# A change to a kernel

A Trainium2 kernel in Tile. Each change is traced through the code before it is run; then its result is given, and at the end why.

## The inputs

From the reference program:

~~~python
D_MODEL = 1024
BATCH = 1
SEQ = 512
DEPTH = 2
A_HEADS = 8
HEAD_DIM = 64
A_WIDTH = A_HEADS * HEAD_DIM
IDX_HEADS = 4
IDX_DIM = 64
TOPK_MAX = 256
Q_BLOCK = 128
ATTN_SCALE = HEAD_DIM ** -0.5
IDX_SCALE = (IDX_DIM ** -0.5) * (IDX_HEADS ** -0.5)
ROPE_THETA = 500000.0
ROT_DIM = HEAD_DIM // 4
B_HEADS = 4
B_DK = 32
B_DV = 64
B_KWIDTH = B_HEADS * B_DK
B_VWIDTH = B_HEADS * B_DV
GATE_RANK = 16
GATE_TAU = 16.0
CHUNK = 64
POOL_WINDOWS = (2, 4, 8, 16)
C_GROUPS = 4
C_GROUP_DIM = 64
C_WIDTH = C_GROUPS * C_GROUP_DIM
MIX_WIDTH = A_WIDTH + B_VWIDTH + C_WIDTH
SPLIT_SIZES = (
    A_WIDTH, A_WIDTH, A_WIDTH,
    IDX_HEADS * IDX_DIM, IDX_DIM, IDX_HEADS,
    B_KWIDTH, B_KWIDTH, B_VWIDTH, B_VWIDTH,
    GATE_RANK,
    C_WIDTH,
)
IN_WIDTH = sum(SPLIT_SIZES)
D_FF = 2816
CONV_WIDTH = 3
EPS = 1e-6
DEPTH_2 = 4
CTX_LEN = 256
GRID_W = 64
N_MIXERS = 3
N_SGU_LAYERS = (DEPTH_2 + 2) // 3
N_RWKV_LAYERS = (DEPTH_2 + 1) // 3
N_MLA_LAYERS = DEPTH_2 // 3
RMS_EPS = 1e-6
def setup_inputs(seed=0):
    out = dict(first_inputs(seed))
    for name, value in second_inputs(seed + 1).items():
        if name != "x":
            out[name + "_2"] = value
    return out
def setup_inputs(seed=0):
    import zlib
    import numpy as np
    out = dict(_drawn_inputs(seed))
    spreads = {}
    factors = {'b_gate': 8.0,
     'gla_norm_g': 5.362,
     'conv_b': 6.097,
     'ctx_2': 4.584,
     'c_ctx_2': 2.786,
     'sgu_gain_2': 8.0,
     'sgu_b_s_2': 8.0,
     'rwkv_w_lora1_2': 4.668,
     'rwkv_w_lora2_2': 4.92,
     'rwkv_a0_2': 8.0,
     'rwkv_k_k_2': 8.0,
     'rwkv_k_a_2': 8.0,
     'rwkv_ln_gain_2': 8.0,
     'rwkv_ln_bias_2': 8.0,
     'mla_q_norm_2': 8.0,
     'mla_kv_norm_2': 8.0,
     'mla_w_uq_2': 3.765,
     'mla_qk_gain_q_2': 8.0,
     'mla_qk_gain_k_2': 8.0}
    for name, (base, spread) in spreads.items():
        noise = np.random.default_rng([zlib.crc32(name.encode()), seed]).standard_normal(out[name].shape)
        drawn = base * np.exp(spread * noise) if base else spread * noise
        out[name] = __import__('jax').numpy.asarray(drawn.astype(out[name].dtype))
    for name, factor in factors.items():
        out[name] = (out[name] * factor).astype(out[name].dtype)
    return out
~~~

## The kernel

This version passes the check below. Parts that the changes do not touch are left out, as marked.

~~~python
import math
from contextlib import ExitStack, contextmanager
import numpy as np
import concourse.bass as bass
import concourse.tile as tile
from concourse import mybir
from concourse.masks import make_identity
F32 = mybir.dt.float32
F32R = mybir.dt.float32r
I32 = mybir.dt.int32
U8 = mybir.dt.uint8
AF = mybir.ActivationFunctionType
ALU = mybir.AluOpType
AX = mybir.AxisListType
PSUM = bass.MemoryType.PSUM
D = 1024
KD = D // 128
S = 512
NCH = S // 128
C = 256
NEG = -1.0e30
class Net:
    def __init__(self, ctx, tc, ins):
        self.tc, self.nc, self.I = tc, tc.nc, ins
        nc = self.nc
        self.cp = ctx.enter_context(tc.tile_pool(name="cp", bufs=1))
# ... lines 27 to 29 left out
        self.ident = cp.tile([128, 128], F32, name="ident")
# ... lines 31 to 37 left out
    def weight_pool(self, raw=2, hi=3, lo=3):
        old = self.wp, self.wbufs
        with self.tc.tile_pool(name="wp", bufs=2) as wp:
# ... lines 41 to 55 left out
    def psum(self, na, nb, nw=0, nn=0):
        with ExitStack() as st:
            pool = lambda n, b: st.enter_context(self.tc.tile_pool(name=n, bufs=b, space=PSUM)) if b else None
            self.pa, self.pb, self.pw, self.pn = pool("pa", na), pool("pb", nb), pool("pw", nw), pool("pn", nn)
            yield
    def acc(self, shape=None):
        return self.pa.tile([128, 512], F32, tag="acc", name="acc")
    def wide(self):
        return self.pw.tile([128, 1024], F32, tag="wide", name="wide")
    def narrow(self):
        return self.pn.tile([128, 1024], F32, tag="narrow", name="narrow")
    def aux(self):
        return self.pb.tile([128, 512], F32, tag="aux", name="aux")
    def columns(self, name, parts, pool=None):
# ... lines 70 to 72 left out
        st = self.sp.tile([128, 128], F32, tag="colstage", name="colstage", bufs=1)
        at, where = 0, {}
# ... lines 75 to 78 left out
        ps = self.aux()
# ... lines 80 to 98 left out
        per = 1024 // n
# ... lines 100 to 130 left out
        for _ in range(3):
# ... lines 132 to 135 left out
    def token_rs(self, tiles, width, pool, eps, nt, want_bc=True, tag=""):
# ... lines 137 to 146 left out
        ps = self.aux()
# ... lines 148 to 162 left out
        ps = self.aux()
# ... lines 164 to 169 left out
    st = []
# ... lines 171 to 175 left out
        ps = net.aux()
# ... lines 177 to 200 left out
ROPE_THETA = 500000.0
# ... lines 202 to 211 left out
def rope_tables(net, cp):
    nc = net.nc
    inv = (np.float32(ROPE_THETA) ** (-(np.arange(0, 16, 2, dtype=np.float32)) / np.float32(16))).astype(np.float32)
# ... lines 215 to 246 left out
class Block1:
    def __init__(self, net, cp):
        self.net, self.cp = net, cp
# ... lines 250 to 256 left out
        net, nc, cp = self.net, self.net.nc, self.cp
# ... lines 258 to 292 left out
        I = self.net.I
# ... lines 294 to 300 left out
        net, nc = self.net, self.net.nc
# ... lines 302 to 309 left out
    def layer(self, l, side=None):
        net, tc = self.net, self.net.tc
        P = self.params(l)
        with tc.tile_pool(name=f"h{l}", bufs=1) as hp:
            with tc.tile_pool(name=f"at{l}", bufs=6) as ap:
                self.attention(l, P, hp, ap)
            with tc.tile_pool(name=f"ff{l}", bufs=3) as fp:
                self.ffn(l, P, hp, fp, side(fp) if side else iter(()))
    def attention(self, l, P, hp, ap):
        net, nc, I = self.net, self.net.nc, self.net.I
# ... lines 320 to 325 left out
        ps = net.acc()
# ... lines 327 to 329 left out
        ps = net.aux()
# ... lines 331 to 338 left out
        ps = net.aux()
# ... lines 340 to 422 left out
        def pooled_group():
            for j in range(2):
# ... lines 425 to 432 left out
                cur, oth = u, a
                s0 = ap.tile([128, S], F32, tag="pool", name="pool", bufs=2)
                for st in steps[0]:
                    eng.memset(oth[:, 0:16], 0.0)
                    eng.tensor_tensor(oth[:, 16:], cur[:, 16:], cur[:, 16 - st:16 + S - st], ALU.add)
                    if cur is u:
                        cur, oth = a, tmp(16 + S)
                    else:
                        cur, oth = oth, cur
# ... lines 442 to 460 left out
                nc.vector.scalar_tensor_tensor(b, ps, P["ps"][:, j:j + 1], a.bitcast(F32), ALU.mult, ALU.subtract)
# ... lines 462 to 484 left out
    def softmax_attention(self, ap, qT, kT, v, bias, mix_tile):
        net, nc = self.net, self.net.nc
# ... lines 487 to 502 left out
        def turned(s, sm, pr, i, e):
# ... lines 504 to 508 left out
            pt = net.acc()
# ... lines 510 to 515 left out
        def values(pT, pr, i, e):
            if (i, e) == (0, 0):
                po[pr] = net.aux()
            h = pr * 2 + e
            p0 = 64 * e
            for j in range(i + 1):
                nc.tensor.matmul(po[pr][p0:p0 + 64, i * 128:i * 128 + 128], lhsT=v[:, j, h * 64:h * 64 + 64],
                                 rhs=pT[:, j * 128:j * 128 + 128], start=(j == 0), stop=(j == i))
            if (i, e) == (NCH - 1, 1):
                a, b = mix_tile(pr)
                net.split(a, b, po[pr])
# ... lines 527 to 538 left out
    def gla(self, l, P, ap, tmp, idxT, qb, kb, vb, rb, mix_tile):
        net, nc, I = self.net, self.net.nc, self.net.I
# ... lines 541 to 544 left out
        ps = net.aux()
        nc.tensor.matmul(ps, lhsT=wg[64:80, :], rhs=idxT[64:80, :], start=True, stop=True)
# ... lines 547 to 557 left out
        A = [ap.tile([128, NCH, 128], F32, tag=f"gA{h}", name=f"gA{h}", bufs=1) for h in range(4)]
# ... lines 559 to 601 left out
        ps = net.aux()
# ... lines 603 to 606 left out
        st = None
        o = ap.tile([128, NCH, 256], F32, name="go", bufs=1)
        for c in range(NCH):
# ... lines 610 to 612 left out
            for h in range(4):
                nc.tensor.matmul(po[:, h * 64:h * 64 + 64], lhsT=A[h][:, c, :], rhs=vb[:, c, h * 64:h * 64 + 64],
                                 start=st is None, stop=True, skip_group_check=True)
            nc.scalar.copy(o[:, c, :], po[:, :256])
            if c < NCH - 1:
                pu = net.aux()
                nc.tensor.matmul(pu[:, :256], lhsT=kdt[:, c * 128:c * 128 + 128], rhs=vb[:, c, :], start=True, stop=True)
                sn = ap.tile([128, 256], F32, tag="gst", name="gst", bufs=2)
                nc.vector.tensor_tensor(sn, pu[:, :256], self.sdiag, ALU.mult)
                if st is not None:
# ... lines 623 to 625 left out
        of = o.rearrange("p c (h e) -> p (c h) e", e=64)
# ... lines 627 to 634 left out
        nc.vector.tensor_tensor(of, of, r[:, :, None].to_broadcast([128, 16, 64]), ALU.mult)
        nc.vector.tensor_tensor(o, o, gg[:, None, :].to_broadcast([128, NCH, 256]), ALU.mult)
        yield
        nc.vector.scalar_tensor_tensor(o, rb, 0.5, o, ALU.mult, ALU.mult)
        for j in range(2):
            ps = net.aux()
            for c in range(NCH):
                nc.tensor.transpose(ps[:, c * 128:c * 128 + 128], o[:, c, j * 128:j * 128 + 128], net.ident)
# ... lines 643 to 645 left out
    def ffn(self, l, P, hp, fp, side):
        net, nc, I = self.net, self.net.nc, self.net.I
# ... lines 648 to 652 left out
        for f0, f1 in ((0, 8), (8, 16), (16, NF)):
            g = []
            for f in range(f0, f1):
                ps = net.acc()
# ... lines 657 to 667 left out
                ps = net.acc()
# ... lines 669 to 675 left out
                g.append((g1, g2))
                next(side, None)
                next(side, None)
            for k in range(KD):
                ps = net.acc()
                net.strip([(ps, 0, S)], net.wcols(w_dn[f0 * 128:f1 * 128, k * 128:k * 128 + 128], 128), g)
                nc.vector.tensor_tensor(net.xT[k], net.xT[k], ps, ALU.add)
                next(side, None)
        for _ in side:
            pass
    def final_norm(self):
        net, nc = self.net, self.net.nc
        P = net.columns("fin", [("g", 8, net.I["final_norm_g"].rearrange("(r c) -> r c", c=128))])
        with net.tc.tile_pool(name="fin", bufs=3) as fp:
# ... lines 690 to 695 left out
class Block2:
    def __init__(self, net, cp, dram):
        self.net, self.cp, self.dram = net, cp, dram
        nc, I = net.nc, net.I
# ... lines 700 to 706 left out
        for j, key in enumerate(("c", "cc")):
# ... lines 708 to 711 left out
        nc.vector.tensor_tensor(self.fold, net.ident[:, 0:2], net.ident[:, 32:34], ALU.add)
        nc.vector.tensor_tensor(self.fold, self.fold, net.ident[:, 64:66], ALU.add)
        nc.vector.tensor_tensor(self.fold, self.fold, net.ident[:, 96:98], ALU.add)
# ... lines 715 to 718 left out
    def ada(self, i, pool):
        net, nc = self.net, self.net.nc
        W = net.I["ada_w_2"][i]
        m = self.mod[i] = self.cp.tile([128, 24, 2], F32, name=f"mod{i}")
        for g in range(6):
            ps = net.aux()
# ... lines 725 to 735 left out
            nc.scalar.copy(e, ps)
            yield
            pq = net.aux()
            for j in range(4):
                nc.tensor.matmul(pq[:, j * 2:j * 2 + 2], lhsT=e[:, j * 128:j * 128 + 128], rhs=self.fold, start=True, stop=True)
            nc.vector.tensor_tensor(m[:, g * 4:g * 4 + 4, :], pq[:, 0:8].rearrange("p (a b) -> p a b", b=2),
                                    self.ada_b[:, i * 24 + g * 4:i * 24 + g * 4 + 4, None].to_broadcast([128, 4, 2]), ALU.add)
        nc.vector.tensor_scalar(m[:, 8:16, :], m[:, 8:16, :], 1.0, None, ALU.add)
        yield
    def hidden(self, i, hp, pool, with_ctx):
        net, nc = self.net, self.net.nc
        T = S + (C if with_ctx else 0)
# ... lines 748 to 759 left out
    def both(self, with_ctx):
        a = self.net.acc()
        out = [(a, 0, S)]
        if with_ctx:
            b = self.net.acc()
            out.append((b[:, :C], S, S + C))
        return out
    def residual(self, i, k, outs):
        nc, m = self.net.nc, self.mod[i]
        for (ps, t0, t1), dst, j in zip(outs, (self.net.xT, self.net.cT), (0, 1)):
            nc.vector.scalar_tensor_tensor(dst[k], ps, m[:, 16 + k, j:j + 1], dst[k], ALU.mult, ALU.add)
    def sgu(self, i, j, with_ctx):
        net, nc, I = self.net, self.net.nc, self.net.I
        tc = net.tc
        T = S + (C if with_ctx else 0)
        NT = T // 128
        w_in, w_out = I["sgu_w_in_2"][j], I["sgu_w_out_2"][j]
        with tc.tile_pool(name=f"sg{i}", bufs=5) as sp:
            hT = self.hidden(i, sp, sp, with_ctx)
            wst = sp.tile([128, SGU_G, 128], F32, name="wst", bufs=1)
            for g4 in range(2):
                raw = sp.tile([128, 4, 128], F32, tag="t", name="wsraw")
                nc.sync.dma_start(raw, I["sgu_w_s_2"][j, g4 * 4:g4 * 4 + 4].rearrange("g p q -> p g q"))
                ps = net.aux()
                for g in range(4):
                    nc.tensor.transpose(ps[:, g * 128:g * 128 + 128], raw[:, g, :], net.ident)
                nc.scalar.copy(wst[:, g4 * 4:g4 * 4 + 4, :].rearrange("p g q -> p (g q)"), ps)
# ... lines 787 to 791 left out
            for blk in range(8):
                w = net.wcols(w_in[:, SGU_W + blk * 256:SGU_W + blk * 256 + 256], 256)
                for c in range(NT):
                    ps = net.acc()
# ... lines 796 to 811 left out
            for f2 in range(8):
                sT = []
                for e in range(2):
# ... lines 815 to 819 left out
                    for ps, t0, t1 in outs:
                        u = ub[:, t0:t1]
                        nc.scalar.activation(u, ps[:, :t1 - t0], AF.Gelu_apprx_tanh)
                        us.append(u)
                    mixed = []
                    for t0, t1 in ((0, S), (S, T))[:1 + with_ctx]:
                        ps = net.aux()
# ... lines 827 to 829 left out
                        mixed.append(ps)
# ... lines 831 to 834 left out
                    for (ps, t0, t1), u, mx in zip(outs, us, mixed):
                        n = t1 - t0
                        m1 = sp.tile([128, 512], F32, tag="t", name="m1")
                        nc.vector.scalar_tensor_tensor(m1[:, :n].rearrange("p (c t) -> p c t", t=128), mx[:, :n].rearrange("p (c t) -> p c t", t=128),
                                                       gain[:, ft:ft + 1], bsb[:, f2:f2 + 1, :].to_broadcast([128, n // 128, 128]), ALU.mult, ALU.add)
# ... lines 840 to 845 left out
                    sT.append((a, bl))
# ... lines 847 to 849 left out
                    for k in range(4):
                        outs = self.both(with_ctx)
                        net.strip(outs, wk, sT, c0=k * 128)
                        self.residual(i, k2 * 4 + k, outs)
    def run(self, layers=(0, 1, 2, 3)):
        net = self.net
        for i in layers:
            kind, j = i % 3, i // 3
            if kind == 1:
                rw = Rwkv(self, i)
# ... lines 860 to 866 stand in the diff
                    self.sgu(i, j, i == 0)
            else:
                Mla(self, i).run()
CH = 64
NS = (S + C) // CH
RK_EPS = 64e-5
DEC = -math.exp(-0.5)
def flip(ap, dim):
    a = [list(p) for p in ap.ap]
    st, n = a[dim]
    a[dim] = [-st, n]
    return bass.AP(tensor=ap.tensor, offset=ap.offset + st * (n - 1), ap=a)
def finish(gen):
    while True:
        try:
            next(gen)
        except StopIteration as e:
            return e.value
def INV_ENG(nc):
    return nc.vector
def chain(*gens):
    for g in gens:
        yield from g
def take(gen, n):
    for _ in range(n):
        if next(gen, gen) is gen:
# ... lines 893 to 916 stand in the diff
        self.dp = b2.dram
        T = S + C
        dt = lambda n, *sh: self.dp.tile(list(sh), F32, name="rw_" + n)
        self.d = {n: dt(n, D, T) for n in ("k", "r", "v", "z", "x", "ks", "bonus")}
        self.d["vt"] = dt("vt", 2, T, D)
        self.d["ar"], self.d["bk"] = dt("ar", 2, D, 2 * T), dt("bk", 2, D, 2 * T)
        self.ec = b2.cp.tile([128, KD, NS, 2], F32, name="rw_ec")
    def params(self, pool):
        I = self.net.I
# ... lines 926 to 940 left out
    def head_scale(self, ap, sq, scale, eps, ps, wide):
        net, nc = self.net, self.net.nc
        n = NS // 2
        ps = ps()
        two = self.bones.rearrange("p (e c) -> p e c", c=64)[:, :, 0]
# ... lines 946 to 954 left out
        nc.scalar.copy(rep, r[:, :, None].to_broadcast([128, 2 * n, 64]))
        yield
        w = wide()
        for c in range(n):
            o = w[c // 4][:, c % 4 * 128:c % 4 * 128 + 128] if isinstance(w, tuple) else w[:, c * 128:c * 128 + 128]
            nc.tensor.transpose(o, rep[:, 2 * c:2 * c + 2, :].rearrange("p e v -> p (e v)"), net.ident)
        yield
        return w if isinstance(w, tuple) else w[:, :2 * n * 64]
    def features(self):
        net, nc, I, i, tc = self.net, self.net.nc, self.net.I, self.i, self.net.tc
        b2, T = self.b2, S + C
        with tc.tile_pool(name="rwx", bufs=1) as xp:
# ... lines 967 to 972 left out
            hp = ((net.xT, net.xpad, S, 0), (net.cT, net.cpad, C, S))
            with tc.tile_pool(name="rwh", bufs=3) as ap:
                for j, (src, pad, n, t0) in enumerate(hp):
# ... lines 976 to 983 left out
            with tc.tile_pool(name="rwa", bufs=6) as ap:
# ... lines 985 to 995 left out
                nc.vector.memset(self.reset.rearrange("p (c t) -> p c t", t=CH)[:, :, 0:1], 0.0)
                w_in, l1, al1 = I["rwkv_w_in_2"][0], I["rwkv_w_lora1_2"][0], I["rwkv_a_lora1_2"][0]
                strips = 0
                for name, c in (("hw", 4), ("ha", 5), ("k", 1), ("r", 0), ("v", 2), ("z", 3)):
                    xs = []
                    for k in range(KD):
# ... lines 1002 to 1005 left out
                        for src, _, n, t0 in hp:
                            nc.vector.scalar_tensor_tensor(t[:, t0:t0 + n], xx[k][:, t0:t0 + n], mu, src[k], ALU.mult, ALU.add)
                        nc.scalar.copy(hi, t)
                        (nc.vector if c >= 4 and k % 2 else nc.gpsimd).tensor_tensor(lo, t, hi.bitcast(F32), ALU.subtract)
                        xs.append((hi, lo))
# ... lines 1011 to 1026 left out
    def feature_out(self, name, f, ps):
        net, nc, ap = self.net, self.net.nc, self.ap
        rows = slice(f * 128, f * 128 + 128)
# ... lines 1030 to 1032 left out
        if name == "ha":
            nc.scalar.copy(self.ha, ps)
            return
        st = ap.tile([128, S + C], F32, tag="rst", name="rst", bufs=2)
# ... lines 1037 to 1039 left out
        else:
            nc.scalar.copy(st, ps)
        nc.sync.dma_start(self.d[name][rows, :], st)
        if name == "v":
            for d in range(2):
                src = st
                if d:
                    src = ap.tile([128, S + C], F32, tag="f", name="vflip")
                    nc.gpsimd.tensor_copy(src[:, :S], flip(st[:, :S], 1))
                    nc.gpsimd.tensor_copy(src[:, S:], flip(st[:, S:], 1))
                w = net.narrow()
                for c in range(NS // 2):
                    nc.tensor.transpose(w[:, c * 128:c * 128 + 128], src[:, c * 128:c * 128 + 128], net.ident)
                vt = ap.tile([128, NS // 2, 128], F32, tag="kq", name="vt", bufs=1)
                nc.scalar.copy(vt.rearrange("p c f -> p (c f)"), w[:, :S + C])
                for c0, n, r0 in ((0, 4, C), (4, 2, 0)):
                    nc.sync.dma_start(self.d["vt"][d, r0:r0 + n * 128, rows].rearrange("(c p) f -> p c f", p=128), vt[:, c0:c0 + n, :])
    def operands(self, f):
        net, nc, ap, P = self.net, self.net.nc, self.ap, self.P
        T = S + C
        rows = slice(f * 128, f * 128 + 128)
# ... lines 1061 to 1072 left out
        for dst, h, wl, b0 in ((th, self.hw, w2, 0), (ta, self.ha, a2, 16)):
            for t0, n in ((0, S), (S, C)):
# ... lines 1075 to 1077 left out
                for d in range(2):
                    nc.scalar.activation(dst[d][:, t0:t0 + n], ps[:, 512 * d:512 * d + n], AF.Tanh, scale=0.5, bias=col(self.hb, b0 + d * 8 + f))
        sq = tmp()
        nc.scalar.activation(sq, kt, AF.Square, scale=col(P["kk"], f))
        hs = finish(self.head_scale(ap, sq, 1.0, 1e-12, net.aux, net.narrow))
# ... lines 1083 to 1085 left out
        ch = lambda t: t.rearrange("p (s t) -> p s t", t=CH)
        for d in range(2):
            kd = ap.tile([128, T], F32, tag="kd", name="kd", bufs=2)
            kds.append(kd)
# ... lines 1090 to 1097 left out
            else:
                nc.vector.tensor_tensor_scan(flip(b, 1), self.reset, flip(ld, 1), 0.0, ALU.mult, ALU.add)
            nc.gpsimd.tensor_tensor(ld, b, ld, ALU.subtract)
            ar = ap.tile([128, NS, 2, CH], F32, tag="st_ar", name="st_ar", bufs=1)
            for t0, n, s0 in ((0, S, 4), (S, C, 0)):
                o = ar[:, s0:s0 + n // CH, 1]
                nc.scalar.activation(o if d == 0 else flip(flip(o, 1), 2), ch(b[:, t0:t0 + n]), AF.Exp)
            nc.vector.tensor_copy(self.ec[:, f, :, d], ar[:, :, 1, CH - 1])
            nc.scalar.activation(ld, ld, AF.Exp)
            nc.scalar.activation(b, b, AF.Exp, scale=-1.0)
            bk = ap.tile([128, NS, 2, CH], F32, tag="st_bk", name="st_bk", bufs=1)
            for t0, n, s0 in ((0, S, 4), (S, C, 0)):
                s1 = s0 + n // CH
                i_ = lambda t: ch(t[:, t0:t0 + n])
                o_ = lambda t: t if d == 0 else flip(flip(t, 1), 2)
                nc.vector.tensor_tensor(o_(ar[:, s0:s1, 0]), i_(ld), i_(kq), ALU.mult)
                nc.vector.tensor_tensor(o_(ar[:, s0:s1, 1]), o_(ar[:, s0:s1, 1]), i_(rt), ALU.mult)
                nc.vector.scalar_tensor_tensor(o_(bk[:, s0:s1, 0]), i_(ta[d]), 0.5, i_(b), ALU.mult, ALU.mult)
                nc.gpsimd.tensor_tensor(o_(bk[:, s0:s1, 1]), i_(kd), i_(b), ALU.mult)
            nc.sync.dma_start(self.d["ar"][d, rows, :], ar.rearrange("p s q t -> p (s q t)"))
            r0 = f * 128
            nc.sync.dma_start(self.d["bk"][d, r0:r0 + 64, :], bk[0:64].rearrange("p s q t -> p (s q t)"))
            dst = self.d["bk"][d, r0 + 64:r0 + 128, :].rearrange("p (s q t) -> p s q t", q=2, t=CH)
            for q in range(2):
                nc.sync.dma_start(dst[:, :, 1 - q, :], bk[64:128, :, q, :])
# ... lines 1123 to 1125 left out
    def bonus(self, f):
        net, nc, ap = self.net, self.net.nc, self.ap
        T = S + C
        rows = slice(f * 128, f * 128 + 128)
# ... lines 1130 to 1133 left out
        ps = net.narrow()
# ... lines 1135 to 1138 left out
    def scan(self):
        net, nc, I, tc = self.net, self.net.nc, self.net.I, self.net.tc
        T = S + C
# ... lines 1142 to 1144 left out
        with tc.tile_pool(name="rwk", bufs=1) as kp, tc.tile_pool(name="rwb", bufs=3) as ap, net.weight_pool(1, 1, 1):
            self.kp, self.ap = kp, ap
            P = self.P = self.params(kp)
            self.mask = kp.tile([128, 2, 64], F32, name="rmask")
            nc.gpsimd.memset(self.mask, 1.0)
            for e in range(2):
                for q, op in ((0, ALU.is_gt), (1, ALU.is_ge)):
                    v = self.mask[64 * e:64 * e + 64, q, :]
                    nc.gpsimd.affine_select(v, v, [[1, 64]], op, 0.0, base=0, channel_multiplier=-1)
            self.bones = self.head_blocks(kp, 1.0, "bones")
# ... lines 1155 to 1173 stand in the diff
                pass
    def ahead(self, k, cur):
        for n in range(3 * k + 1, 3 * k + 4):
            while self.groups < n - 1:
# ... lines 1178 to 1208 stand in the diff
            src = v[d, r0:r0 + n * CH, k * 128 + 64 * e:k * 128 + 64 * e + 64].rearrange("(s p) v -> p s v", p=CH)
            self.net.nc.sync.dma_start(dst[:, d], src)
    @staticmethod
    def blocks(t, e, h, g=None):
        p0 = (e * 2 + h) * 24
        return (t[p0:p0 + 24] if g is None else t[p0 + 8 * g:p0 + 8 * g + 8]).rearrange("x j i -> j x i")
    def pairs(self, k, cur):
# ... lines 1216 to 1259 stand in the diff
        A = ap.tile([96, 32, 32], F32, tag="invA", name="invA", bufs=1)
        nc.sync.dma_start(A, cur["md"])
        Tm = ap.tile([96, 32, 32], F32, tag="invT", name="invT", bufs=1)
        eng = nc.gpsimd
        eng.memset(Tm, 0.0)
        eng.memset(bass.AP(tensor=Tm.tensor, offset=Tm.offset, ap=[list(Tm.ap[0]), [33, 32]]), 1.0)
        yield
        for j in range(31):
            n = 31 - j
            pr = ap.tile([96, 256], F32, tag="invP", name="invP", bufs=1)
            pv = pr[:, :n * (j + 1)].rearrange("p (i c) -> p i c", c=j + 1)
            eng.tensor_tensor(pv, A[:, j, j + 1:32][:, :, None].to_broadcast([96, n, j + 1]),
                              Tm[:, j, 0:j + 1][:, None, :].to_broadcast([96, n, j + 1]), ALU.mult)
            eng.tensor_tensor(Tm[:, j + 1:32, 0:j + 1], Tm[:, j + 1:32, 0:j + 1], pv, ALU.subtract)
            yield
        nc.scalar.activation(A, Tm.rearrange("p i c -> p c i"), AF.Copy, scale=-1.0)
        nc.sync.dma_start(mt[0], A)
        nc.sync.dma_start(mt[1], Tm)
        TA = cur["TT"] = ap.tile([128, 3, 2, 4, CH], F32, tag="TT", name="TT", bufs=2)
        T1 = ap.tile([128, 24, 32], F32, tag="T1", name="T1", bufs=1)
        TF = TA.rearrange("p g d s t -> p (g d s) t")
        for e in range(2):
            nc.sync.dma_start(T1[64 * e:64 * e + 32], self.blocks(mt[1], e, 0))
            for h in range(2):
                q = 64 * e + 32 * h
                nc.sync.dma_start(TF[q:q + 32, :, 32 * h:32 * h + 32], self.blocks(mt[0], e, h))
            nc.gpsimd.memset(TF[64 * e + 32:64 * e + 64, :, 0:32], 0.0)
        for _ in range(8):
            yield
        for g in range(3):
            XF = cur["G", g].rearrange("p e d s q t -> p e (d s) q t")
            pw = net.acc()
            for x in range(8):
                for e in range(2):
                    a, bq = slice(64 * e, 64 * e + 32), slice(64 * e + 32, 64 * e + 64)
# ... lines 1295 to 1298 left out
            for e in range(2):
                bq = slice(64 * e + 32, 64 * e + 64)
                nc.scalar.copy(W[bq].rearrange("p a b -> p (a b)"), pw[bq, :256])
            yield
            pz = net.acc()
            for x in range(8):
                for e in range(2):
                    a, bq = slice(64 * e, 64 * e + 32), slice(64 * e + 32, 64 * e + 64)
                    nc.tensor.matmul(pz[a, x * 32:x * 32 + 32], lhsT=W[bq, x, :], rhs=TF[bq, g * 8 + x, 32:64],
                                     start=True, stop=True, tile_position=(64 * e + 32, 64 * e))
            yield
            for e in range(2):
                a = slice(64 * e, 64 * e + 32)
# ... lines 1312 to 1361 stand in the diff
            u3 = pu[:, :128].rearrange("p (d v) -> p d v", v=64)
            ec = self.ec[:, k, s, :, None].to_broadcast([128, 2, 64])
            if st is not None:
                nc.vector.tensor_tensor(sn, u3, st, ALU.add)
                nc.vector.tensor_tensor(sn, sn, ec, ALU.mult)
# ... lines 1367 to 1390 stand in the diff
        yield
        for p, t0, t1 in zip(ps, (0, S), (S, T)):
            nc.vector.tensor_tensor(y[:, t0:t1], y[:, t0:t1], p[:, :t1 - t0], ALU.subtract)
        yield
        sq = ap.tile([128, T], F32, tag="f", name="ysq")
        nc.scalar.activation(sq, y, AF.Square)
        yield
        hs = yield from self.head_scale(ap, sq, 1.0 / 64, RK_EPS, net.acc, lambda: (net.acc(), net.acc()))
        z, bonus = (ap.tile([128, T], F32, tag="f", name="ld_" + n) for n in "zb")
        nc.sync.dma_start(bonus, self.d["bonus"][rows, :])
# ... lines 1401 to 1414 left out
        for f in range(KD):
            if f % 4 == 0:
                hi, lo = net.wtile([(0, net.I["rwkv_w_out_2"][0][rows, f * 128:f * 128 + 512])], 1, 512)
            a, b = net.acc(), net.acc()
            outs = [(a, 0, S), (b[:, :C], S, T)]
# ... lines 1420 to 1425 left out
NT2 = (S + C) // 128
def axial_tables():
    row = np.repeat(np.arange(S // 64, dtype=np.float32), 64)
    colp = np.tile(np.arange(64, dtype=np.float32), S // 64)
    inv = (np.float32(10000.0) ** (-np.arange(16, dtype=np.float32) / np.float32(16))).astype(np.float32)
    ang = np.concatenate([row[:, None] * inv, colp[:, None] * inv], axis=-1).astype(np.float32)
    f = lambda a: np.ascontiguousarray(np.tile(a.T.astype(np.float32), (4, 1)))
    return f(np.cos(ang)), f(np.sin(ang))
class Mla:
    def __init__(self, b2, i):
        self.b2, self.net, self.i = b2, b2.net, i
    def run(self):
        net, nc, I, tc = self.net, self.net.nc, self.net.I, self.net.tc
        i, T = self.i, S + C
# ... lines 1440 to 1442 left out
        with ExitStack() as es:
# ... lines 1444 to 1450 left out
            for j, n in enumerate(("mla_qk_gain_q_2", "mla_qk_gain_k_2")):
# ... lines 1452 to 1456 left out
            for b in range(4):
                src = b ^ 1
                nc.vector.tensor_scalar(perm[:, 32 * b:32 * b + 32], net.ident[:, 32 * src:32 * src + 32], -1.0 if b % 2 == 0 else 1.0, None, ALU.mult)
# ... lines 1460 to 1467 left out
            with net.psum(6, 2), tc.tile_pool(name="mla1", bufs=3) as ap:
                hT = self.b2.hidden(i, ap, ap, True)
                raw = [ap.tile([128, T], F32, name=f"ckr{k}", bufs=1) for k in range(2)]
                for k in range(2):
                    outs = self.b2.both(True)
                    net.strip(outs, net.wcols(w_in[:, 768 + k * 128:896 + k * 128], 128), hT)
                    for ps, t0, t1 in outs:
                        nc.scalar.copy(raw[k][:, t0:t1], ps[:, :t1 - t0])
# ... lines 1476 to 1482 left out
                ps = net.aux()
# ... lines 1484 to 1487 left out
                ps = net.aux()
                for c in range(NT2):
                    nc.tensor.transpose(ps[:, c * 64:c * 64 + 64], kr[:, c * 128:c * 128 + 128], net.ident[0:64, 0:64])
                nc.scalar.copy(krt.rearrange("p c d -> p (c d)"), ps[:, :NT2 * 64])
                self.normed(raw, ckv, cols["kvn"], 256, ((0, NCH), (NCH, 2)), ap)
                rawq = [ap.tile([128, S], F32, name=f"cqr{k}", bufs=1) for k in range(6)]
                for k in range(6):
                    ps = net.acc()
                    net.strip([(ps, 0, S)], net.wcols(w_in[:, k * 128:k * 128 + 128], 128), hT)
                    nc.scalar.copy(rawq[k], ps)
                for h in range(MH):
                    ps = net.acc()
# ... lines 1500 to 1506 left out
            with net.psum(2, 2, 2), tc.tile_pool(name="mla2", bufs=2) as ap:
                self.heads(ap, cq, ckv, krt, kr2, zd, gr, gn, perm)
    def normed(self, raw, out, gain, width, parts, pool):
        net, nc = self.net, self.net.nc
        for c0, nt in parts:
            t0, t1 = c0 * 128, (c0 + nt) * 128
            rs, bc = net.token_rs([r[:, t0:t1] for r in raw], width, pool, EPS, nt, tag="m")
            for k, r in enumerate(raw):
                nc.vector.scalar_tensor_tensor(r[:, t0:t1], r[:, t0:t1], gain[:, k:k + 1], bc, ALU.mult, ALU.mult)
                net.split(out[k][0][:, t0:t1], out[k][1][:, t0:t1], r[:, t0:t1])
    def rotate(self, perm, src, dst, pool, p):
        net, nc = self.net, self.net.nc
        ps = net.aux()
# ... lines 1520 to 1522 left out
        nc.vector.tensor_tensor(dst, src, self.cos[:p], ALU.mult)
        nc.vector.tensor_tensor(dst, dst, t[:p], ALU.add)
    def heads(self, ap, cq, ckv, krt, kr2, zd, gr, gn, perm):
        net, nc, I, i = self.net, self.net.nc, self.net.I, self.i
        T = S + C
# ... lines 1528 to 1530 left out
        def project(p, os):
            for k2 in range(2):
                hi, lo = net.wtile([(0, w_out[p * 256:p * 256 + 256, k2 * 512:k2 * 512 + 512])], 2, 512)
                for k in range(4):
                    ps = net.acc()
                    net.strip([(ps, 0, S)], r3(hi, lo, 2), os, c0=k * 128)
                    self.b2.residual(i, k2 * 4 + k, [(ps, 0, S)])
        for p in range(MH // 2):
# ... lines 1539 to 1543 left out
            for c in range(NT2):
                ps = net.acc()
# ... lines 1546 to 1551 left out
                nc.scalar.copy(kn[:, c], p4[:, :, 0, :])
            nc.vector.tensor_tensor(k2, k2, kr2[:, :, None].to_broadcast([128, NT2, 2]), ALU.add)
# ... lines 1554 to 1560 left out
            nc.gpsimd.tensor_tensor(krs, krt[:, :, None, :].to_broadcast([128, NT2, 2, 64]), rk[:, :, :, None].to_broadcast([128, NT2, 2, 64]), ALU.mult)
            KT = []
            for e in range(3):
                kh = ap.tile([128, T], F32R, tag=f"KTh{e}", name=f"KTh{e}")
                kl = ap.tile([128, T], F32R, tag=f"KTl{e}", name=f"KTl{e}", bufs=1)
                for t0, t1 in ((0, S), (S, T)):
                    ps = net.aux()
                    for c in range(t0 // 128, t1 // 128):
                        src = kn[:, c, e] if e < 2 else krs[:, c].rearrange("p e d -> p (e d)")
                        nc.tensor.transpose(ps[:, c * 128 - t0:c * 128 - t0 + 128], src, net.ident)
                    net.split(kh[:, t0:t1], kl[:, t0:t1], ps[:, :t1 - t0])
                KT.append((kh, kl))
            qh, sqs = [], []
            for e in range(3):
# ... lines 1575 to 1579 left out
                ps = net.acc()
# ... lines 1581 to 1583 left out
                sqs.append(sq)
                a = ap.tile([128, S], F32R, tag=f"qh{e}", name="qh", bufs=1)
                b = ap.tile([128, S], F32R, tag=f"ql{e}", name="ql", bufs=1)
                qh.append((a, b))
# ... lines 1588 to 1599 left out
                qh.append((a, b))
            ps = net.aux()
            for c in range(NCH):
                ct = slice(c * 128, c * 128 + 128)
                nc.tensor.matmul(ps[:, c * 2:c * 2 + 2], lhsT=sqs[2][:, ct], rhs=self.halves, start=True, stop=False, skip_group_check=True)
                for e in range(2):
                    nc.tensor.matmul(ps[:, c * 2 + e:c * 2 + e + 1], lhsT=sqs[e][:, ct], rhs=net.ones[:, 0:1], start=False, stop=True, skip_group_check=True)
# ... lines 1607 to 1613 left out
            if pending is not None:
                project(*pending)
            os = []
            for e in range(2):
                h64 = slice(64 * e, 64 * e + 64)
                pt = net.acc()
                for c in range(NCH):
                    ct = slice(c * 128, c * 128 + 128)
                    sc = net.wide()
                    for k0, k1, qr in ((0, S, qh[3]), (S, T, qh[2])):
                        o = sc[:, k0:k1]
                        first = True
                        for qq, kk, r in ((qh[e], KT[e], slice(0, 128)), (qr, KT[2], h64)):
                            for a, b in ((0, 0), (0, 1), (1, 0)):
                                nc.tensor.matmul(o, lhsT=qq[a][r, ct], rhs=kk[b][r, k0:k1], start=first,
                                                 stop=r is h64 and (a, b) == (1, 0))
# ... lines 1630 to 1672 left out
def network(tc, *args):
    I = dict(zip(_INS + _CONSTS, args))
    out = args[-1]
    with ExitStack() as ctx:
        net = Net(ctx, tc, I)
        dram = ctx.enter_context(tc.tile_pool(name="dram", bufs=1, space=bass.MemoryType.DRAM))
        cp = ctx.enter_context(tc.tile_pool(name="b2c", bufs=1))
        net.residual_tiles(ctx.enter_context(tc.tile_pool(name="res", bufs=1)))
        with net.psum(4, 4), net.weight_pool(), tc.tile_pool(name="b1c", bufs=1) as b1c:
            with tc.tile_pool(name="ld", bufs=1) as lp:
# ... lines 1683 to 1688 left out
        net.residual_tiles(None, ctx.enter_context(tc.tile_pool(name="resc", bufs=1)))
        with net.psum(6, 2), tc.tile_pool(name="ldc", bufs=1) as lp:
            load_tokens(net, I["ctx_2"][0], 2, net.cT, lp)
        b2.run()
        with net.psum(6, 2), tc.tile_pool(name="st", bufs=1) as lp:
            store_tokens(net, net.xT, NCH, out[0], lp)
def kernel(**inputs):
# ... lines 1696 to 1701 left out
    for name in _INS + _CONSTS:
        a = np.ascontiguousarray(host[name])
        arrays["in_" + name] = a
        args.append(nc.dram_tensor("in_" + name, a.shape, mybir.dt.from_np(a.dtype), kind="ExternalInput").ap())
    args.append(nc.dram_tensor("out_x", (1, S, D), F32, kind="ExternalOutput").ap())
# ... lines 1707 to 1710 left out
~~~

## The check

Each version is built for the chip and then run in the instruction-level simulator with its race detector on. The run must end, and the outputs must be finite and agree with the reference within bounds. A version can fail by a data race, a semaphore race, a deadlock, NaN or inf, wrong values, a read of memory that it has not written, or a refusal by the build. The simulator fills memory that was never written with NaN and refuses most reads of bytes that still belong to an earlier tile. Tile gives a tile its slot at its first write; tiles of one tag take their slots in the order in which the code first writes them, while other ready work may be reordered; a deadlock over slots is found when the kernel is built.

## Change 1, to the kernel above

~~~diff
--- before.py
+++ after.py
@@ -860,7 +860,7 @@
                 with net.weight_pool():
                     with net.psum(0, 2, 2, 1):
                         rw.features()
-                with net.psum(6, 2):
+                with net.psum(4, 4):
                     rw.scan()
             elif kind == 0:
                 with net.weight_pool(), net.psum(6, 2):
@@ -893,24 +893,16 @@
             return
         yield
 def weave(main, n, side):
-    credit = [0.0] * len(side)
-    for _ in main:
-        for j, (g, m) in enumerate(side):
-            credit[j] += m / n
-            while credit[j] >= 1.0:
-                credit[j] -= 1.0
+    done = [0] * len(side)
+    for i, _ in enumerate(main):
+        for j, (g, m, *w) in enumerate(side):
+            f0, f1 = w or (0.0, 1.0)
+            while done[j] < m * min(1.0, ((i + 1) / n - f0) / (f1 - f0)):
+                done[j] += 1
                 next(g, None)
-    for g, m in side:
+    for g, *_ in side:
         for _ in g:
             pass
-def alternate(a, b):
-    live = True
-    while live:
-        live = False
-        for g in (a, b):
-            if next(g, g) is not g:
-                live = True
-                yield
 class Rwkv:
     def __init__(self, b2, i):
         self.b2, self.net, self.i = b2, b2.net, i
@@ -1155,19 +1147,20 @@
             self.bavg = self.head_blocks(kp, 1.0 / 64, "bavg")
             self.groups = 0
             cur = [{} for k in range(KD)]
-            n_pairs = sum(1 for _ in self.pairs(0, cur[0]))
-            n_inv = sum(1 for _ in alternate(self.inverse(0, cur[0]), self.pairs(1, cur[1])))
+            finish(self.pairs(0, cur[0]))
+            weave(self.inverse(0, cur[0]), 47, [(self.pairs(1, cur[1]), 31)])
             for _ in self.products(0, 0, cur[0]):
                 pass
             out = None
             for k in range(KD):
                 side = [(self.ahead(k, cur), 36)]
                 if out is not None:
-                    side.append((out, 60))
+                    side += [(take(out, 12), 12, 0.0, 0.3), (out, 8, 0.3, 1.0)]
                 if k + 1 < KD:
-                    side.append((self.inverse(k + 1, cur[k + 1]), n_inv - n_pairs + 4))
+                    inv = self.inverse(k + 1, cur[k + 1])
+                    side += [(take(inv, 33), 33, 0.0, 0.5), (inv, 14, 0.7, 1.0)]
                 if k + 2 < KD:
-                    side.append((self.pairs(k + 2, cur[k + 2]), n_pairs + 4))
+                    side.append((self.pairs(k + 2, cur[k + 2]), 31))
                 weave(self.steps(k, cur[k]), 6 * NS, side)
                 out = self.output(k, cur[k])
             for _ in out:
@@ -1178,31 +1171,28 @@
                 yield
             if n // 3 < KD:
                 yield from self.products(n // 3, n % 3, cur[n // 3])
-    def load_two(self, name, k, g):
-        t = self.ap.tile([128, 2, 4, 2, CH], F32, tag=name, name=name, bufs=2)
-        self.net.nc.sync.dma_start(t.rearrange("p d s q x -> p d (s q x)"),
-                                   self.d[name[:2]][:, k * 128:k * 128 + 128, g * 512:g * 512 + 512].rearrange("d p x -> p d x"))
+    def load_two(self, name, k, g, d, bufs):
+        t = self.ap.tile([128, 4, 2, CH], F32, tag=name, name=name, bufs=bufs)
+        self.net.nc.sync.dma_start(t.rearrange("p s q x -> p (s q x)"), self.d[name[:2]][d, k * 128:k * 128 + 128, g * 512:g * 512 + 512])
         return t
     def products(self, k, g, cur):
         net, nc, ap = self.net, self.net.nc, self.ap
-        bk = self.load_two("bk2", k, g)
-        ar = self.load_two("ar2", k, g)
+        ar = [self.load_two("ar2", k, g, d, 4) for d in range(2)]
         VU = ap.tile([128, 2, 2, 4, CH], F32, tag="VU", name="VU", bufs=2)
         for e in range(2):
             self.load_values(VU[64 * (1 - e):64 * (1 - e) + 64, e], k, e, g * C, 4)
         TK = ap.tile([128, 2, 2, 4, CH], F32, tag="TK", name="TK", bufs=2)
         cur["TK", g], cur["ar", g], cur["VU", g] = TK, ar, VU
-        yield
-        pt = [net.acc(), net.acc()]
-        for d in range(2):
+        bks = [self.load_two("bk2", k, g, d, 2) for d in range(2)]
+        yield
+        for d, bk in enumerate(bks):
+            pt = net.acc()
             for s in range(4):
                 for e in range(2):
-                    c = 256 * d + 64 * s
                     h = slice(64 * e, 64 * e + 64)
-                    nc.tensor.transpose(pt[e][:, c:c + 64], bk[h, d, s].rearrange("p q x -> p (q x)"), net.ident[h, h])
+                    nc.tensor.transpose(pt[:, 256 * e + 64 * s:256 * e + 64 * s + 64], bk[h, s].rearrange("p q x -> p (q x)"), net.ident[h, h])
+            nc.scalar.copy(TK[:, :, d].rearrange("p e s t -> p e (s t)"), pt.rearrange("p (e x) -> p e x", e=2))
             yield
-        for e in range(2):
-            nc.scalar.copy(TK[:, e].rearrange("p d s t -> p (d s t)"), pt[e])
     def load_values(self, dst, k, e, r0, n):
         v = self.d["vt"]
         for d in range(2):
@@ -1216,44 +1206,31 @@
         net, nc, ap = self.net, self.net.nc, self.ap
         hf = [slice(0, 64), slice(64, 128)]
         md = cur["md"] = self.dp.tile([96, 32, 32], F32, tag="rw_md", name="rw_md", bufs=3)
-        nxt = self.load_pairs(k, 0)
-        yield
-        for g in range(3):
-            bk, ar, V = nxt
-            if g < 2:
-                nxt = self.load_pairs(k, g + 1)
-            G = cur["G", g] = ap.tile([128, 2, 2, 4, 2, CH], F32, tag="G", name="G", bufs=6)
-            NV = cur["NV", g] = ap.tile([128, 2, 4, CH], F32, tag="NV", name="NV", bufs=6)
-            for d in range(2):
-                pg = [net.acc(), net.acc()]
-                for s in range(4):
-                    for e, f in ((0, 0), (1, 1), (0, 1), (1, 0)):
-                        nc.tensor.matmul(pg[e][hf[f], 128 * s:128 * s + 128], lhsT=bk[hf[e], d, s, f, :],
-                                         rhs=ar[hf[e], d, s].rearrange("p q x -> p (q x)"), start=True, stop=True)
-                    if s % 2:
-                        yield
-                for e in range(2):
-                    nc.vector.tensor_tensor(G[:, e, d], pg[e].rearrange("p (s q t) -> p s q t", q=2, t=CH),
-                                            self.mask[:, None].to_broadcast([128, 4, 2, CH]), ALU.mult)
+        gd = [(g, d) for g in range(3) for d in range(2)]
+        load = lambda i: (self.load_two("bk1", k, *gd[i], 2), self.load_two("ar1", k, *gd[i], 2))
+        nxt = load(0)
+        yield
+        for i, (g, d) in enumerate(gd):
+            bk, ar = nxt
+            if i < 5:
+                nxt = load(i + 1)
+            if d == 0:
+                G = cur["G", g] = ap.tile([128, 2, 2, 4, 2, CH], F32, tag="G", name="G", bufs=7)
+            pg = [net.acc(), net.acc()]
+            for s in range(4):
+                for e, f in ((0, 0), (1, 1), (0, 1), (1, 0)):
+                    nc.tensor.matmul(pg[e][hf[f], 128 * s:128 * s + 128], lhsT=bk[hf[e], s, f, :],
+                                     rhs=ar[hf[e], s].rearrange("p q x -> p (q x)"), start=True, stop=True)
                 yield
             for e in range(2):
-                for h in range(2):
-                    q = 64 * e + 32 * h
-                    nc.sync.dma_start(self.blocks(md, e, h, g), G[q:q + 32, e].rearrange("p d s q t -> p (d s) q t")[:, :, 0, 32 * h:32 * h + 32])
-            pn = net.acc()
-            for d in range(2):
-                for s in range(4):
-                    for e in range(2):
-                        nc.tensor.matmul(pn[hf[e], 256 * d + 64 * s:256 * d + 64 * s + 64], lhsT=G[hf[1 - e], e, d, s, 0, :],
-                                         rhs=V[hf[1 - e], d, s, :], start=True, stop=True)
-                yield
-            nc.scalar.copy(NV.rearrange("p d s v -> p (d s v)"), pn)
-    def load_pairs(self, k, g):
-        bk, ar = self.load_two("bk1", k, g), self.load_two("ar1", k, g)
-        V = self.ap.tile([128, 2, 4, CH], F32, tag="V1", name="V1", bufs=2)
-        for e in range(2):
-            self.load_values(V[64 * (1 - e):64 * (1 - e) + 64], k, e, g * C, 4)
-        return bk, ar, V
+                nc.vector.tensor_tensor(G[:, e, d], pg[e].rearrange("p (s q t) -> p s q t", q=2, t=CH),
+                                        self.mask[:, None].to_broadcast([128, 4, 2, CH]), ALU.mult)
+            yield
+            if d:
+                for e in range(2):
+                    for h in range(2):
+                        q = 64 * e + 32 * h
+                        nc.sync.dma_start(self.blocks(md, e, h, g), G[q:q + 32, e].rearrange("p d s q t -> p (d s) q t")[:, :, 0, 32 * h:32 * h + 32])
     def inverse(self, k, cur):
         net, nc, ap = self.net, self.net.nc, self.ap
         mt = self.dp.tile([2, 96, 32, 32], F32, tag="rw_mt", name="rw_mt", bufs=2)
@@ -1312,50 +1289,54 @@
                 nc.scalar.activation(TF[a, g * 8:g * 8 + 8, 32:64], pz[a, :256].rearrange("p (x c) -> p x c", c=32), AF.Copy, scale=-1.0)
             yield
     def steps(self, k, cur):
-        cur["y"] = self.ap.tile([128, S + C], F32, tag="yacc", name="yacc", bufs=2)
+        cur["y"] = self.ap.tile([128, 2, S + C], F32, tag="yacc", name="yacc", bufs=2)
+        cur["st"] = None
+        self.values(cur, 0)
         for s in range(NS):
             yield from self.step(k, cur, s)
             if s % 4 == 3:
                 self.groups += 1
+    def values(self, cur, s):
+        G, VU = cur["G", s // 4], cur["VU", s // 4]
+        ps = cur["A", s] = self.net.aux()
+        h = [slice(0, 64), slice(64, 128)]
+        for d in range(2):
+            for e in range(2):
+                self.net.nc.tensor.matmul(ps[h[e], d * 64:d * 64 + 64], lhsT=G[h[1 - e], e, d, s % 4, 0, :], rhs=VU[h[1 - e], e, d, s % 4, :],
+                                          start=True, stop=s == 0, skip_group_check=True)
     def step(self, k, cur, s):
         net, nc, ap = self.net, self.net.nc, self.ap
         g, q = s // 4, s % 4
-        G, NV, TK, ar, VU = (cur[n, g] for n in ("G", "NV", "TK", "ar", "VU"))
-        TT = cur["TT"]
-        st = cur.get("st")
+        G, TK, ar, VU = (cur[n, g] for n in ("G", "TK", "ar", "VU"))
+        TT, st = cur["TT"], cur["st"]
         h = [slice(0, 64), slice(64, 128)]
+        de = [(d, e) for d in range(2) for e in range(2)]
+        ps = cur["A", s]
+        py = net.aux()
         if st is not None:
-            ps = net.aux()
-            for d in range(2):
-                for e in range(2):
-                    nc.tensor.matmul(ps[h[e], d * 64:d * 64 + 64], lhsT=ar[h[e], d, q, 0, :], rhs=st[h[e], d, :], start=True, stop=True)
-            yield
-            rh = ap.tile([128, 2, 64], F32, tag="rh", name="rh", bufs=2)
-            nc.vector.tensor_tensor(rh, ps[:, :128].rearrange("p (d v) -> p d v", v=64), NV[:, :, q, :], ALU.add)
-            yield
-        else:
-            rh = NV[:, :, q, :]
+            for d, e in de:
+                nc.tensor.matmul(ps[h[e], d * 64:d * 64 + 64], lhsT=ar[d][h[e], q, 0, :], rhs=st[h[e], d, :], start=False, stop=True, skip_group_check=True)
+        yield
+        rh = ap.tile([128, 2, 64], F32, tag="rh", name="rh", bufs=2)
+        nc.vector.tensor_copy(rh, ps[:, :128].rearrange("p (d v) -> p d v", v=64))
+        if st is not None:
+            for d, e in de:
+                nc.tensor.matmul(py[h[e], d * 64:d * 64 + 64], lhsT=st[h[e], d, :], rhs=ar[d][h[e], q, 1, :], start=True, stop=False, skip_group_check=True)
+        yield
         ps = net.aux()
-        for d in range(2):
-            for e in range(2):
-                nc.tensor.matmul(ps[h[e], d * 64:d * 64 + 64], lhsT=TT[h[e], g, d, q, :], rhs=rh[h[e], d, :], start=True, stop=True)
+        for d, e in de:
+            nc.tensor.matmul(ps[h[e], d * 64:d * 64 + 64], lhsT=TT[h[e], g, d, q, :], rhs=rh[h[e], d, :], start=True, stop=True)
         yield
         p3 = ps[:, :128].rearrange("p (d v) -> p d v", v=64)
         nc.scalar.copy(VU[h[0], 0, :, q, :], p3[h[0]])
         nc.vector.tensor_copy(VU[h[1], 1, :, q, :], p3[h[1]])
+        if s < NS - 1:
+            self.values(cur, s + 1)
         yield
         if s < NS - 1:
             pu = net.aux()
-            for d in range(2):
-                for e in range(2):
-                    nc.tensor.matmul(pu[h[e], d * 64:d * 64 + 64], lhsT=TK[:, e, d, q, :], rhs=VU[:, e, d, q, :], start=True, stop=True)
-        py = net.aux()
-        for d in range(2):
-            for e in range(2):
-                o = py[h[e], d * 64:d * 64 + 64]
-                if st is not None:
-                    nc.tensor.matmul(o, lhsT=st[h[e], d, :], rhs=ar[h[e], d, q, 1, :], start=True, stop=False, skip_group_check=True)
-                nc.tensor.matmul(o, lhsT=VU[:, e, d, q, :], rhs=G[:, e, d, q, 1, :], start=st is None, stop=True, skip_group_check=True)
+            for d, e in de:
+                nc.tensor.matmul(pu[h[e], d * 64:d * 64 + 64], lhsT=TK[:, e, d, q, :], rhs=VU[:, e, d, q, :], start=True, stop=True)
         yield
         if s < NS - 1:
             sn = ap.tile([128, 2, 64], F32, tag="st", name="st", bufs=2)
@@ -1367,24 +1348,20 @@
             else:
                 nc.vector.tensor_tensor(sn, u3, ec, ALU.mult)
             cur["st"] = sn
-        y = cur["y"]
+        for d, e in de:
+            nc.tensor.matmul(py[h[e], d * 64:d * 64 + 64], lhsT=VU[:, e, d, q, :], rhs=G[:, e, d, q, 1, :], start=st is None, stop=True, skip_group_check=True)
         for d in range(2):
             c = (8 + (s if d == 0 else 3 - s)) if s < 4 else (s - 4 if d == 0 else 11 - s)
-            dst = y[:, c * 64:c * 64 + 64]
-            if d:
-                dst = flip(dst, 1)
-            o = py[:, d * 64:d * 64 + 64]
-            if s in (0, 1, 4, 5, 6, 7):
-                nc.scalar.copy(dst, o)
-            else:
-                nc.vector.tensor_tensor(dst, dst, o, ALU.add)
+            dst = cur["y"][:, d, c * 64:c * 64 + 64]
+            nc.scalar.copy(flip(dst, 1) if d else dst, py[:, d * 64:d * 64 + 64])
         yield
     def output(self, k, cur):
         net, nc, ap, P = self.net, self.net.nc, self.ap, self.P
         T = S + C
         rows = slice(k * 128, k * 128 + 128)
         col = lambda t, j: t[:, j:j + 1]
-        y = cur["y"]
+        nc.gpsimd.tensor_tensor(cur["y"][:, 0], cur["y"][:, 0], cur["y"][:, 1], ALU.add)
+        y = cur["y"][:, 0]
         ps = [net.acc(), net.acc()]
         for p, t0, t1 in zip(ps, (0, S), (S, T)):
             nc.tensor.matmul(p[:, :t1 - t0], lhsT=self.bavg, rhs=y[:, t0:t1], start=True, stop=True)
~~~

### Trace

**Step 1, the hunks in order.**
- `run`: the scan's PSUM changes from `psum(6, 2)` to `psum(4, 4)`, so tag `acc` has 4 banks and tag `aux` has 4.
- `weave`: credits become windows `(g, m, f0, f1)`, and `alternate` is removed.
- `scan`: the counts are fixed at 47, 31, 33 and 14, and `take` splits `out` and `inv`.
- `load_two`: one direction per tile, [128,4,2,64], with `bufs` passed in. `products`: `ar` is a list of two, with one `pt` per direction.
- `pairs`: loads per (g,d), `G` at 7 bufs, and no `NV` or `V1`.
- `steps` and `values`: `yacc` gains a direction axis. `cur["A", s]` is an aux bank that receives G·V ahead of time.
- `step`: the state product is added into `cur["A", s]` with `start=False`. `py` is opened early and closed late.
- `output`: gpsimd sums the two halves of `yacc`.

**Step 2, PSUM total.** Each `acc` or `aux` tile is 512 fp32, one bank. 4 + 4 = 8 banks, the same total as 6 + 2.

**Step 3, SBUF.** `G` is 2·2·4·2·64·4 = 8 KiB per slot, so one more adds 8 KiB. `yacc` goes from 3 to 6 KiB in 2 slots, adding 6. `NV` removes 12, `V1` 4, and `bk1`, `ar1`, `bk2` 4 each. `ar2` stays at 8 KiB. The net is 14 KiB less.

**Step 4, does each group exist before it is used?** `steps(k)` calls `values(cur, 0)`, which needs `VU` of group 0. For k=0, `products(0, 0)` was drained before. For k≥1, `ahead(k-1)` reaches n=3k and `weave` drains its sides. `values(cur, 4)` runs in step s=3, about main trip 22, and needs n=3k+1. The gate `self.groups < n - 1` is already open at `groups` = 3k, and about 11 calls have been made for a generator of three yields. n=3k+2 opens after trip 24 and is needed near trip 46. The last, n=3k+3, opens at trip 48. All are in time.

**Step 5, `weave` arithmetic.** `f0, f1 = w or (0.0, 1.0)` takes a two-element list or the default. With m=12 and window 0–0.3, `take(out, 12)` is used up before `(out, 8, 0.3, 1.0)` begins. A shorter generator is harmless because of `next(g, None)`, and the final loop drains in list order. `step` has six yields on each path, matching 6·NS = 72.

**Step 6, `products`.** `pt` columns are 256e+64s. The copy target `TK[:, :, d]` as p e (s t) has 2×256 elements, matching `pt` as p e x. Both directions fill `TK` before `pu` reads it. `ar2` has 4 slots, enough for two groups of two. In `pairs`, the `md` DMAs run after d=1, when both halves of `G` are written.

**Step 7, can the slots deadlock?** The aux first writes in a middle step run py(s), ps, A(s+1), pu, with A(s) older. A(s) is released by the `rh` copy, which `ps` needs anyway. pu takes the slot after A(s+1), so the live set is at most py, ps, A(s+1), pu, which is four. py(s+1) needs one of these released, and none of their readers depends on py(s+1). At s=0, `py` is first written after `pu`, which also fits. For `acc`, the pairs, inverse, products and output streams each release a tile through readers that need no later `acc` tile, on the printed lines. The 7 `G` slots: an eighth needs group 0 of k, read only by steps 0 to 3, which do not use `pairs(k+2)`. No cycle appears. The omitted lines of `output` are not judged.

**Step 8, `yacc` coverage.** For d=0, s=0..3 gives c=8..11 and s=4..11 gives 0..7. For d=1, s=0..3 gives 11..8 and s=4..11 gives 7..0. Each half is fully written by copies. The sum is gpsimd in SBUF, which is legal.

**Step 9, written bits in `values`.** Does G·V survive until the state product is added? The four matmuls of `values(cur, 1)` all go to one bank:
- (d0,e0): partitions 0–63, columns 0–63, `start=True`.
- (d0,e1): partitions 64–127, columns 0–63, `start=True`.
- (d1,e0): partitions 0–63, columns 64–127, `start=True`.
- (d1,e1): partitions 64–127, columns 64–127, `start=True`.

The Trainium skill's PSUM page says that a first matmul clears the written bits over the whole 2 KiB bank on every quadrant its output touches, while the data stays. The third matmul therefore clears the bits of columns 0–63 on quadrants 0 and 1, and the fourth does so on quadrants 2 and 3. After the call only columns 64–127 have their bits set.

**Step 10, the accumulation in step 1.** `ps = cur["A", s]`, then `nc.tensor.matmul(ps[h[e], d * 64:...], ..., start=False, ...)`. For d=0 the bits are clear, so the product ar·st overwrites G·V. For d=1 the bits are set and the sum is right. `rh[:, 0]` thus lacks the value term that the old code added through `NV`. `skip_group_check=True` leaves the bits alone. At s=0 there is no state product, so both directions are right. From s=1 to s=11 direction 0 is wrong, for each of the eight k.

**Step 11, the same question for `py`.** When `st` exists, the four matmuls with `start=True, stop=False` leave bits only on columns 64–127. The later G·VU matmuls use `start=st is None`, which is False. For d=0 they overwrite and lose the state term. The old code closed each (d,e) region before opening the next, so its second matmul found its bits set. Here another region's start falls between the pair.

**Step 12, could order rescue it?** All these writes are on TensorE into one bank, and the skill says matmuls run in program order. Swapping the two directions would only move the loss to d=1. The data is initialised everywhere read, so nothing becomes NaN from this; G·V is discarded, not unwritten.

**Step 13, row tiles.** `values` feeds partitions `h[e]` from rows `h[1-e]`, and the state product feeds them from rows `h[e]`. The PSUM page warns about concurrent writes from different row tiles. In step 1 `st` comes from `pu`, issued after `values(cur, 1)` and read by VectorE first, so the state product follows well behind. That leaves no firm collision.

**Step 14, weighing.** The space, group timing, slots and coverage checks close. The fault of steps 9 to 11 is certain on every schedule. It drops whole terms of the forward-direction recurrence in eleven of twelve chunks, far beyond rounding, and it reaches the output through `output`. The values stay finite as far as the printed lines show. The forecast is a completed run with wrong values.

Verdict before the run: it gives wrong values (chance of passing: 4 in 100).

### Result

The version failed with a data race.

~~~text
PsumBankConflict: PSUM bank conflict (core 0): PE WRITE(acc_21774) and the earlier PE WRITE(acc_21774) both use PSUM bank 2, partitions 0-31, and nothing orders them: the earlier instruction is PE instruction #12486 and engine PE is only synchronized with PE instructions through #12484. PSUM collision: two Tensor Engine matmuls from different row tiles (stationary operands at SBUF partitions 0 and 64, tiling mode 64x128) write the same PSUM bank quadrant (partitions 0-127 and 0-127) without ordering. The PE array runs different row tiles of one tiling mode concurrently; on trn2 this is NRT error 1004 (PSUM_COLLISION) at 4 or more fp32 columns per matmul and silently wrong sums at 1-2 columns.
Prior Instruction I-21775 :  PE Matmult out=[dt.float32@acc_21774_set:[[512, 128], [1, 64]]] in=[dt.float32@ident_61_set:[[128, 64], [1, 64]], dt.float32@bk2_21770_set:[[512, 64], [1, 128]]] start_tensor_calc=True stop_tensor_calc=True is_transpose=True tile_size=(64, 128) tile_position=(0, 0) 
Current Instruction I-21776 :  PE Matmult out=[dt.float32@acc_21774_set+256:[[512, 128], [1, 64]]] in=[dt.float32@ident_61_set+8256:[[128, 64], [1, 64]], dt.float32@bk2_21770_set+32768:[[512, 64], [1, 128]]] start_tensor_calc=True stop_tensor_calc=True is_transpose=True tile_size=(64, 128) tile_position=(64, 0) 
~~~

## Trying a fix

The message names two PE transposes into acc_21774, at offset 0 and at +256. Their `bk2` rows start at partitions 0 and 64, so they are row tiles (0, 0) and (64, 0) of mode 64x128, both writing partitions 0-127 of bank 2. In `products` the change puts both `e` halves into one `pt` at column `256 * e + 64 * s`; at s=0 the second follows with no wait. The old code kept one bank per `e`. Each row tile needs its own bank again; two `acc` tiles per direction supply that and keep the per-direction load and copy. Steps 9 to 11 also found a fault this run had not reached: the d=1 starts in `values` and in the state part of `py` clear the d=0 bits. Starting only at d=0 mends both.

~~~diff
--- before.py
+++ after.py
@@ -1187,10 +1187,11 @@
         yield
         for d, bk in enumerate(bks):
-            pt = net.acc()
+            pt = [net.acc(), net.acc()]
             for s in range(4):
                 for e in range(2):
                     h = slice(64 * e, 64 * e + 64)
-                    nc.tensor.transpose(pt[:, 256 * e + 64 * s:256 * e + 64 * s + 64], bk[h, s].rearrange("p q x -> p (q x)"), net.ident[h, h])
-            nc.scalar.copy(TK[:, :, d].rearrange("p e s t -> p e (s t)"), pt.rearrange("p (e x) -> p e x", e=2))
+                    nc.tensor.transpose(pt[e][:, 64 * s:64 * s + 64], bk[h, s].rearrange("p q x -> p (q x)"), net.ident[h, h])
+            for e in range(2):
+                nc.scalar.copy(TK[:, e, d].rearrange("p s t -> p (s t)"), pt[e][:, :256])
             yield
     def load_values(self, dst, k, e, r0, n):
@@ -1304,5 +1305,5 @@
             for e in range(2):
                 self.net.nc.tensor.matmul(ps[h[e], d * 64:d * 64 + 64], lhsT=G[h[1 - e], e, d, s % 4, 0, :], rhs=VU[h[1 - e], e, d, s % 4, :],
-                                          start=True, stop=s == 0, skip_group_check=True)
+                                          start=d == 0, stop=s == 0, skip_group_check=True)
     def step(self, k, cur, s):
         net, nc, ap = self.net, self.net.nc, self.ap
@@ -1322,5 +1323,5 @@
         if st is not None:
             for d, e in de:
-                nc.tensor.matmul(py[h[e], d * 64:d * 64 + 64], lhsT=st[h[e], d, :], rhs=ar[d][h[e], q, 1, :], start=True, stop=False, skip_group_check=True)
+                nc.tensor.matmul(py[h[e], d * 64:d * 64 + 64], lhsT=st[h[e], d, :], rhs=ar[d][h[e], q, 1, :], start=d == 0, stop=False, skip_group_check=True)
         yield
         ps = net.aux()
~~~

Each transpose bank now sees one row tile, and each accumulation bank one start per quadrant before any addition, so both directions keep both terms. `products` takes two `acc` banks of four at a time, while `pairs` may hold two; their readers need no later `acc` tile on the printed lines. The remaining doubt is `cur["A", s]`, whose two row tiles rely on the wait through `pu` and `sn`. A pass is likelier than not. Chance of passing: 74 in 100.

The patched version passed the check.

The pass confirms separate banks per row tile as the cure for the reported race; the patched version was not run on a chip. The three `start` and bank changes ran together, so no run shows the written-bit fault or its repair alone. The pass also accepts the order through `pu` and `sn`. Given up is the single `pt` per direction: each direction takes two half-used `acc` banks and two copies. No further place shows.

## Why change 1 failed

The PSUM page of the Trainium skill gives the deciding rule: different row tiles of one tiling mode may not write one bank and quadrant at the same time. Disjoint columns do not help, and in-order matmul issue does not supply the ordering. Before the change `pt[e]` separated the row tiles. A chip would be harmed: the page records error 1004 for such writes at four or more fp32 columns, and each write here has 64.

The trace in hindsight. Step 6 is where the race was missed. What it counts holds: "`pt` columns are 256e+64s", and the copy's shape matches. It never asked which rows each `e` reads. The removed `pt[e]` and the added `256 * e`, beside `h = slice(64 * e, 64 * e + 64)`, showed two row tiles moved into one bank.

Step 13 stated the row-tile warning and tried it only on `values` and the state product. That pair is ordered through VectorE, but the step never returned to `products`. Step 12's appeal to program order is not a general protection across row tiles. Step 14 therefore ranked wrong values first.

The written-bit fault of steps 9 to 11 is supported by the printed code and the PSUM page, though the failing run reported only the race. The patched version does not have it: `start=d == 0` in `values` and in the state part of `py` leaves direction 1's first write to find its bits clear and overwrite. Step 3's recount, 14 KiB less, holds. Step 7 says that group 0 of `G` is "read only by steps 0 to 3"; that is not exact, since the `md` DMAs in `pairs` and the `XF` view in `inverse` take it too. Both belong to generators drained before `steps(k)` starts and need nothing of `pairs(k+2)`, so its conclusion on the slots stands.

To carry over. When a change merges PSUM tiles or swaps the index that selects a tile, list for each matmul or transpose the operand's start partition and the output's bank and quadrants. Two row tiles of one mode in one bank and quadrant need ordering, even at disjoint columns.
